# A change to a kernel

A Trainium2 kernel in raw Bass. Each change is traced through the code before it is run; then its result is given, and at the end why.

## The inputs

From the reference program:

~~~python
D_MODEL = 1024
BATCH = 1
SEQ = 256
DEPTH = 2
DEC_BATCH = 1
DEC_SEQ = 256
PAST_LEN = 128
N_EVEN = (DEPTH + 1) // 2
N_ODD = DEPTH // 2
ALPHA = (2.0 * DEPTH) ** 0.25
BETA = (8.0 * DEPTH) ** -0.25
LN_EPS = 1e-5
D_FF = 2816
CONV_W = 4
CONV_PAD_LEFT = 2
ML_WIDTH = D_MODEL
ML_HEADS = 4
ML_DH = ML_WIDTH // ML_HEADS
ML_QKV_BLOCK = 4
ML_NBLK = ML_WIDTH // ML_QKV_BLOCK
ML_CHUNK = 128
LRU_WIDTH = D_MODEL
LRU_BLOCKS = 16
LRU_BDIM = LRU_WIDTH // LRU_BLOCKS
LRU_C = 8.0
HG_HEADS = 8
HG_DH = 128
HG_WIDTH = HG_HEADS * HG_DH
HG_CHUNK = 16
RET_HEADS = 4
RET_DK = 256
RET_DV = 256
RET_QK_WIDTH = RET_HEADS * RET_DK
RET_WIDTH = RET_HEADS * RET_DV
RET_CHUNK = 128
ROPE_BASE = 10000.0
EVEN_SIZES = [ML_WIDTH, ML_WIDTH, LRU_WIDTH, LRU_WIDTH]
ODD_SIZES = [HG_WIDTH] * 5 + [RET_QK_WIDTH, RET_QK_WIDTH, RET_WIDTH, RET_WIDTH]
EVEN_IN = sum(EVEN_SIZES)
ODD_IN = sum(ODD_SIZES)
kernel_name = 'hybrid_bidir_mlstm_rglru_hgrn2_retnet_encoder'
~~~

The reference program's inputs, by name, type and shape:

~~~text
x_prompt: float32 [1, 256, 1024]
x_sample: float32 [1, 256, 1024]
ffn_a_w_in: float32 [2, 1024, 5632]
ffn_a_w_out: float32 [2, 2816, 1024]
ffn_b_w_in: float32 [2, 1024, 5632]
ffn_b_w_out: float32 [2, 2816, 1024]
ln_g: float32 [2, 3, 1024]
ln_b: float32 [2, 3, 1024]
ev_w_in: float32 [1, 1024, 4096]
ev_w_out: float32 [1, 2048, 1024]
ml_conv_w: float32 [1, 4, 1024]
ml_conv_b: float32 [1, 1024]
ml_wq: float32 [1, 256, 4, 4]
ml_wk: float32 [1, 256, 4, 4]
ml_wv: float32 [1, 256, 4, 4]
ml_w_ig: float32 [1, 2, 3072, 4]
ml_b_ig: float32 [1, 2, 4]
ml_w_fg: float32 [1, 2, 3072, 4]
ml_b_fg: float32 [1, 2, 4]
ml_norm_g: float32 [1, 1024]
lru_conv_w: float32 [1, 4, 1024]
lru_conv_b: float32 [1, 1024]
lru_w_a: float32 [1, 2, 16, 64, 64]
lru_b_a: float32 [1, 2, 1024]
lru_w_x: float32 [1, 2, 16, 64, 64]
lru_b_x: float32 [1, 2, 1024]
lru_lambda: float32 [1, 2, 1024]
od_w_in: float32 [1, 1024, 9216]
od_w_out: float32 [1, 2048, 1024]
hg_lb_logits: float32 [2, 1024]
hg_norm_g: float32 [1, 1024]
ret_norm_g: float32 [1, 1024]
~~~

## The kernel

This version passes the check below. Parts that the changes do not touch are left out, as marked.

~~~python
from contextlib import ExitStack
import concourse.bass as bass
import numpy as np
from concourse import mybir
F32 = mybir.dt.float32
F32R = mybir.dt.float32r
U8 = mybir.dt.uint8
ALU = mybir.AluOpType
ACT = mybir.ActivationFunctionType
P = 128
SEQS, L = 2, 256
T = SEQS * L
SB = L // P
NB = SEQS * SB
D = 1024
KD = D // P
FF = 2816
FT = FF // P
KH = FT // 2
DEPTH = 2
ALPHA = (2.0 * DEPTH) ** 0.25
EPS = 1e-5
IN_SLOTS, OUT_SLOTS = 2 * FT, 2 * KD
EV_SLOTS, OD_SLOTS = 5 * KD, 10 * KD
NH = 4
HT = 2
HG = 8
LEVELS = 7
BY_ACT = (0, 2, 4, 6)
BY_DVE = tuple(k for k in range(KD) if k not in BY_ACT)
SUB_POOL = (4, 5, 6, 7)
LOW_DVE = (4, 7)
# ... lines 33 to 38 stand in the diff
                  ("lb", 2 * KD), ("hg_g", KD), ("ret_g", KD)):
    VEC[_name] = sum(n for _, n in VEC.values()), _n
NV = sum(n for _, n in VEC.values())
CON = {}
for _name, _n in (("ident", P), ("mean_d", P), ("mean_256", P), ("ones", P), ("tri", 2 * L), ("bd", 32),
                  ("mean_128", P)):
    CON[_name] = sum(n for _, n in CON.values()), _n
NC = sum(n for _, n in CON.values())
NO = 2 * L + NH * 3 * P
def build(nc, a):
    off = [(nc.sbuf_base + 63) // 64 * 64]
    def at(name, shape, dt, where):
        return nc.alloc_sbuf_tensor_at(name, shape, dt, offset=where)
    def size(shape, dt):
        n = 1
        for s in shape[1:]:
            n *= s
        return (n * (1 if dt == U8 else 4) + 31) // 32 * 32
    def sb(name, shape, dt=F32, area=off):
        t = at("sb_" + name, shape, dt, area[0])
        area[0] += size(shape, dt)
        assert area[0] <= nc.sbuf_usable_end, (name, area[0], nc.sbuf_usable_end)
        return t
    w4 = sb("w4", [P, 3, KD, 4])
    wf = sb("wf", [P, 2, KD, 4, NH])
    off[0] = (off[0] + 511) // 512 * 512
    x = sb("x", [P, KD, T])
    xh = sb("xh", [P, KD, T], F32R)
    xl = sb("xl", [P, KD, T], F32R)
    raw = sb("raw", [P, 2, KH * P])
    wh = sb("wh", [P, 2, KH * P], F32R)
    wl = sb("wl", [P, 2, KH * P], F32R)
    con = sb("con", [P, NC - P])
    mean_r = sb("mean_r", [P, P], F32R)
# ... lines 73 to 79 stand in the diff
    gT = sb("gT", [P, 2, NB, NH])
    odd_area = [off[0]]
# ... lines 82 to 89 stand in the diff
    fa = [free]
    hh = sb("hh", [P, FT, T], F32R, fa)
    hl = sb("hl", [P, FT, T], F32R, fa)
    sg = sb("sg", [P, 2, T], F32, fa)
    hf = sb("hf", [P, 2, T], F32, fa)
    lt = at("sb_lt", [P, 4, T], F32, fa[0] - 4 * T * 4)
# ... lines 96 to 101 stand in the diff
    yB = ma[0]
    yhB = sb("yhB", [P, KD, T], F32R, ma)
    ylB = sb("ylB", [P, KD, T], F32R, ma)
    q_all = at("sb_q_all", [P, KD, T], F32, free)
    k_all = at("sb_k_all", [P, KD, T], F32, free + KD * T * 4)
    tmp = ma[0]
    va = [tmp]
    vT = sb("vT", [P, NB, D], F32, va)
    e0 = [ev_area[0] - 4 * T * 4]
    cc = sb("cc", [P, T], F32, e0)
    cv = sb("cv", [P, SEQS, L], F32, e0)
    gw = sb("gw", [P, 2, P], F32, e0)
    bd = sb("bd", [P, 3, P], F32, e0)
    assert e0[0] <= ev_area[0]
    e1 = [va[0]]
    gf = at("sb_gf", [NH, 2, T], F32, ev_area[0] - 2 * T * 4)
    th = sb("th", [P, 2, 2, T], F32, e1)
    la = sb("la", [P, 2, T], F32, e1)
    lgl = sb("lgl", [P, T], F32, e1)
    e1[0] += 256
    e2 = [e1[0]]
# ... lines 123 to 127 left out
    g1 = sb("g1", [NH, 2, T], F32, e2)
    g2 = sb("g2", [NH, 2, T], F32, e2)
# ... lines 130 to 168 left out
    def vc(name, i, n=1):
        return vec[:, bass.ds(VEC[name][0] + i, n)]
# ... lines 171 to 179 left out
    def spread(ap, B):
        return ap[:, :, :, None].to_broadcast([P, 2, T // (2 * B), B])
    with ExitStack() as ctx:
        ps = ctx.enter_context(nc.psum_tensor("ps", [P, 8, T], F32))
        def sem(name):
            return ctx.enter_context(nc.semaphore("s_" + name))
        const_in, odd_in, out_done = sem("const_in"), sem("odd_in"), sem("out_done")
        x_in = [[sem(f"x_in{q}_{k}") for k in range(0, KD, 2)] for q in range(SEQS)]
        raw_in, bd_in = [sem("raw_in0"), sem("raw_in1")], sem("bd_in")
        hi_done, lo_done, w_used = sem("hi_done"), sem("lo_done"), sem("w_used")
        prep_d, prep_a = sem("prep_d"), sem("prep_a")
        step_done = sem("step_done")
        y_done, mean_mm, sum_done, sq_done = sem("y_done"), sem("mean_mm"), sem("sum_done"), sem("sq_done")
        centre_in, mean_r_in = sem("centre_in"), sem("mean_r_in")
        var_mm, var_in, rstd_done = sem("var_mm"), sem("var_in"), sem("rstd_done")
        half_mm = sem("half_mm")
        msq_done, mean_ev, sub_done, sub_pool = sem("msq_done"), sem("mean_ev"), sem("sub_done"), sem("sub_pool")
        x_dve, x_act, xh_done, xl_pool, xl_dve = (sem(n) for n in ("x_dve", "x_act", "xh_done", "xl_pool", "xl_dve"))
        scaled = sem("scaled")
        silu_done, glu_done, h_done = sem("silu_done"), sem("glu_done"), sem("h_done")
# ... lines 200 to 207 stand in the diff
            sem(n) for n in ("den_mm", "abs_done", "dmax_done", "att_done", "z_done"))
        pv_mm, hv_done, hsq_done = (sem(n) for n in ("pv_mm", "hv_done", "hsq_done"))
        hvar_mm, hvar_in, hrstd_done = sem("hvar_mm"), sem("hvar_in"), sem("hrstd_done")
        mix_done = sem("mix_done")
        lzero, lu_ev, lx_done, lg_mm, gelu_done, lt_done = (
            sem(n) for n in ("lzero", "lu_ev", "lx_done", "lg_mm", "gelu_done", "lt_done"))
        la_done, lw_done, lsq_done, lix_done = (
            sem(n) for n in ("la_done", "lw_done", "lsq_done", "lix_done"))
        a_sig, a_i, a_q, a_kq, a_g, a_vt_mm, a_vt = (
            sem(n) for n in ("a_sig", "a_i", "a_q", "a_kq", "a_g", "a_vt_mm", "a_vt"))
        a_diag_mm, a_diag, a_cp, a_lv_mm, a_up, a_pred = (
            sem(n) for n in ("a_diag_mm", "a_diag", "a_cp", "a_lv_mm", "a_up", "a_pred"))
        a_off_mm, a_off, a_pv, a_sq, a_var, a_vin, a_rstd = (
            sem(n) for n in ("a_off_mm", "a_off", "a_pv", "a_sq", "a_var", "a_vin", "a_rstd"))
        r_q, r_k, rv_ev, rg_ev, rvt_mm, rvt_ev, rqk_mm, ratt_done, rz_ev, rz_done = (
            sem(n) for n in ("r_q", "r_k", "rv_ev", "rg_ev", "rvt_mm", "rvt_ev", "rqk_mm", "ratt_done", "rz_ev",
                             "rz_done"))
        rsq_done = sem("rsq_done")
        kinds = ["ffn", "even", "ffn", "ffn", "odd", "ffn"]
        own = {"ffn": IN_SLOTS, "even": EV_SLOTS, "odd": OD_SLOTS}
# ... lines 228 to 318 left out
        def _(pool):
            pool.sem_inc(lo_done, 2)
            def lo(kt, sl):
                pool.wait_ge(hi_done, sl.n + 3)
                n = kt * P
                pool.tensor_tensor(wl[:, sl.par, 0:n], raw[:, sl.par, 0:n], wh[:, sl.par, 0:n].bitcast(F32),
                                   ALU.subtract).then_inc(lo_done, 1)
# ... lines 326 to 329 left out
                    for j in range(1, 3):
                        lo(kt, Slot(n0, i, 2, j))
                lo(kt, Slot(n0, n // 2 - 1, 2, 1))
                if last:
                    lo(last, Slot(n0, n // 2 - 1, 2, 2))
            def low_of_x(n, q, tiles):
                g = SEQS * n + q
                for k in tiles:
                    pool.wait_ge(xh_done, KD * g + k + 1)
                    if n and k in BY_ACT:
                        pool.wait_ge(x_act, len(BY_ACT) * (g - SEQS) + upto(BY_ACT, k))
                    pool.tensor_tensor(xl[:, k, part(q)], x[:, k, part(q)], xh[:, k, part(q)].bitcast(F32),
                                       ALU.subtract).then_inc(xl_pool, 1)
            def centre(ln):
                pool.wait_ge(mean_ev, ln + 1)
                pool.wait_ge(sq_done, KD * ln + KD - 1)
                for k in SUB_POOL:
                    pool.tensor_tensor(x[:, k, part(0)], x[:, k, part(0)], lt[:, 1, part(0)],
                                       ALU.subtract).then_inc(sub_pool, 1)
            for q in range(SEQS):
                lo(KD, Slot(0, 0, 2, q))
# ... lines 351 to 357 stand in the diff
                if kind == "ffn":
                    los(IN_SLOTS, KD, n0, KH, begun=True)
                    los(OUT_SLOTS, KH, n0 + IN_SLOTS, 0)
                elif kind == "even":
                    los(EV_SLOTS, KD, n0, KD, begun=True)
                    los(KD, KD, n0 + EV_SLOTS, KD if more else 0)
                else:
                    los(OD_SLOTS, KD, n0, KD, begun=True)
                    los(KD, KD, n0 + OD_SLOTS, KD if more else 0)
                centre(st)
                if more:
                    if kind == "ffn":
                        lo(KD, Slot(stages[st + 1][1], 0, 2, 0))
                        low_of_x(st + 1, 0, LOW_POOL[:3])
                    else:
                        low_of_x(st + 1, 0, LOW_POOL[:1])
                    lo(KD, Slot(stages[st + 1][1], 0, 2, 1))
                    low_of_x(st + 1, 0, LOW_POOL[3:] if kind == "ffn" else LOW_POOL[1:])
                    low_of_x(st + 1, 1, LOW_POOL)
        @block.tensor
        def _(pe):
# ... lines 379 to 584 left out
            def even(n0, st, rest):
# ... lines 586 to 598 left out
                def inner(t):
# ... lines 600 to 614 left out
                    mm.then_inc(vt_mm, 1)
# ... lines 616 to 642 left out
                                               q_all[:, HT * h + z, q * L:(q + 1) * L],
                                               start=z == 0, stop=z == HT - 1)
                    mm.then_inc(qk_mm, 1)
                pe.wait_ge(rows_a, 7)
                pe.wait_ge(q_ev, KD)
                pe.wait_ge(k_ev, KD)
                keys_queries(0)
                pe.wait_ge(g_done, 1)
                for d in range(2):
                    for b in range(NB):
                        o = (d * NB + b) * NH
                        mm = pe.transpose(ps[:, 4, o:o + NH], gi[:, d, b * P:(b + 1) * P], ident[0:NH, 0:NH])
                mm.then_inc(gT_mm, 1)
                def early_out(f, ks=None):
                    def y_b(k):
                        if f == 0 and k in (0, KD - 1):
                            pe.wait_ge(mix_done, KD - (k == 0))
                        return yhB[:, k, :]
                    proj(EV_F_BANKS[f], KD, sl(EV_F[f]), y_b, lambda k: ylB[:, k, :], ks=ks)
                pe.wait_ge(vt_ev, KD)
                for h in range(NH):
# ... lines 664 to 683 stand in the diff
                    elif h == 2:
                        pe.wait_ge(z_done, 3)
                        early_out(5)
                    else:
                        pe.wait_ge(z_done, 5)
                        of_x(0, sl(EV_Z[3, 0]))
                    for d, E in enumerate((Ef, Eb)):
                        pe.wait_ge(s_done, 2 * h + d + 1)
                        for q in range(SEQS):
                            pe.matmul(ps[:, 2 + d, q * L:(q + 1) * L], cn("ones"), E[:, q, 0:L], start=True, stop=False)
                            o = q * L + (P if d == 0 else 0)
                            mm = pe.matmul(ps[:, 2 + d, o:o + P], cn("ones"), E[:, q, L:L + P], start=False, stop=True)
                        mm.then_inc(den_mm, 1)
                    if h == 0:
                        early_out(1)
                    elif h == 1:
                        pe.wait_ge(part_in, 3)
                        early_out(4)
                    elif h == 2:
                        pe.wait_ge(z_done, 4)
                        of_x(0, sl(EV_Z[2, 0]))
# ... lines 705 to 915 left out
            for st, (kind, n0, fi) in enumerate(stages):
                if kind == "ffn":
                    ffn_in(fi, n0, st, rest)
                    if st == 0:
                        pe.wait_ge(const_in, 16 * 8)
                        pe.wait_ge(mean_r_in, 1)
# ... lines 922 to 934 left out
                            return y_h[:, k, :]
                        return tile
                    if kind == "even":
                        pe.wait_ge(dmax_done, 2 * NH)
                        pe.wait_ge(part_in, KD - 1)
                    else:
                        pe.wait_ge(hv_done, 2 * NH)
                    rest = out_phase(st, n0 + own[kind], KD, [(y, lambda k: y_l[:, k, :])])
            for k in sorted(rest):
                rest[k]()
        @block.scalar
        def _(act):
            def split(kt, sl):
                act.wait_ge(raw_in[sl.par], 16 * (sl.half + 1))
                act.wait_ge(w_used, sl.n + 1)
                act.activation(wh[:, sl.par, 0:kt * P], raw[:, sl.par, 0:kt * P], ACT.Copy).then_inc(hi_done, 1)
            def ln_and_exp():
                act.preload_act_table_set("natural_log_exp_and_others")
            def used(sl):
                act.wait_ge(w_used, sl.n + 3)
# ... lines 955 to 961 stand in the diff
                act.activation(sp[:, 1, :], sp[:, 1, :], ACT.Exp, scale=-1.0).then_inc(prep_a, 1)
                act.wait_ge(prep_a, 2)
                act.activation(sp[:, 1, :], sp[:, 1, :], ACT.Ln, bias=1.0).then_inc(prep_a, 1)
                act.wait_ge(prep_d, 1)
                act.activation(lb[:, 0:2, :], lb[:, 0:2, :], ACT.Exp).then_inc(prep_a, 1)
            def ffn(fi, n0, nxt, ln):
                def tile(i, b, after, begun=False):
                    if not begun:
                        split(KD, Slot(n0, i, 4, 2 * b + 1))
                    split(after, Slot(n0, i, 4, 2 * b + 2))
                    used(Slot(n0, i, 4, 2 * b))
                    act.wait_ge(glu_done, FT * fi + 2 * i + b + 1)
                    act.activation(sg[:, b, :], ps[:, 2 * b, :], ACT.Silu).then_inc(silu_done, 1)
                tile(0, 0, KD, begun=True)
                tile(0, 1, KD)
                with act.Fori(1, FT // 2 - 1) as i:
                    tile(i, 0, KD)
                    tile(i, 1, KD)
                tile(FT // 2 - 1, 0, KD)
                tile(FT // 2 - 1, 1, KH)
# ... lines 982 to 984 left out
            def out_splits(n0, kt, nxt, ln, n=OUT_SLOTS, begun=1):
                for j in range(begun, 5):
                    split(kt, Slot(n0, 0, 2, j))
                    if j == n // KD + 1:
                        act.wait_ge(y_done, YN * ln + 3)
                        act.activation(xh[:, 0, :], x[:, 0, :], ACT.Copy).then_inc(centre_in, 1)
# ... lines 991 to 996 left out
            def layer_norm(ln, kind):
# ... lines 998 to 1007 left out
                def rstd(q):
                    m = SEQS * ln + q
                    act.wait_ge(rstd_done, 2 * m + 1)
                    act.activation(ps[:, VAR_BANK[q], part(q)], lt[:, 3, part(q)], ACT.Exp, scale=-0.5).then_inc(rstd_done, 1)
                def tile(q, k):
# ... lines 1013 to 1020 left out
                    elif more:
                        act.wait_ge(x_dve, len(BY_DVE) * m + upto(BY_DVE, k))
                        act.activation(h_k, x_k, ACT.Copy).then_inc(xh_done, 1)
# ... lines 1024 to 1027 left out
                act.activation(lt[:, 1, part(0)], ps[:, MEAN_BANK[0], part(0)], ACT.Copy).then_inc(mean_ev, 1)
# ... lines 1029 to 1046 left out
            def head_rstd(c, r):
# ... lines 1048 to 1051 left out
                act.activation(r, r, ACT.Exp, scale=-0.5).then_inc(hrstd_done, 1)
            def even(n0):
                def sl(j):
                    return Slot(n0, 0, 2, j)
                def inner_out(t):
                    act.wait_ge(q_mm, t + 1)
                    act.activation(q_all[:, t, :], ps[:, QKV_BANKS[0], :], ACT.Copy).then_inc(q_ev, 1)
                    act.wait_ge(k_mm, t + 1)
                    act.activation(k_all[:, t, :], ps[:, QKV_BANKS[1], :], ACT.Copy, scale=1.0 / 16.0).then_inc(k_ev, 1)
                    act.wait_ge(vt_mm, t + 1)
                    act.activation(vT[:, :, t * P:(t + 1) * P], blocks(ps[:, QKV_BANKS[2], :]), ACT.Copy).then_inc(vt_ev, 1)
# ... lines 1063 to 1070 left out
                def decay(t):
                    act.wait_ge(lt_done, 4 * t + 2)
                    for d in range(2):
                        act.activation(la[:, d, :], th[:, 0, d, :], ACT.Exp,
# ... lines 1075 to 1081 left out
                def lru_in(t):
# ... lines 1083 to 1087 left out
                    act.activation(lum[:, :, 2:2 + L], seqs(ps[:, 1, :]), ACT.Copy).then_inc(lu_ev, 1)
                lru_in(0)
                for t in range(KD):
# ... lines 1091 to 1096 left out
                    else:
                        act.wait_ge(vt_mm, t)
                        act.wait_ge(c_lin, t)
                    act.activation(um[:, :, 2:2 + L], seqs(ps[:, 0, :]), ACT.Copy).then_inc(u_ev, 1)
# ... lines 1101 to 1125 left out
                        split(KD, sl(ev_g(t) + 2))
                ln_and_exp()
                act.wait_ge(lix_done, KD)
                act.wait_ge(vt_mm, KD)
                for d in range(2):
                    y = 32 * (2 * d + 1)
                    act.activation(gf[:, d, :], ps[y:y + NH, 6, :], ACT.Identity, bias=gb[y:y + NH, 0:1]).then_inc(rows_a, 1)
                act.wait_ge(rows_a, 2)
                act.activation(g1[:], gf[:], ACT.Abs).then_inc(rows_a, 1)
                act.wait_ge(rows_a, 3)
                act.activation(g1[:], g1[:], ACT.Exp, scale=-1.0).then_inc(rows_a, 1)
                act.wait_ge(rows_a, 4)
                act.activation(g2[:], g1[:], ACT.Ln, bias=1.0).then_inc(rows_a, 1)
                for d in range(2):
                    y = 64 * d
                    act.activation(gi[:, d, :], ps[y:y + NH, 6, :], ACT.Identity, bias=gb[y:y + NH, 0:1]).then_inc(rows_a, 1)
                inner_out(KD - 1)
                split(KD, sl(EV_F[0]))
                gelu(KD - 1)
                split(KD, sl(EV_F[1]))
                act.wait_ge(gT_mm, 1)
# ... lines 1147 to 1158 stand in the diff
                slots = {0: (26, 27, 28), 1: (29, 30, 31, 32), 2: (33, 34, 35), 3: (36, 37, 38)}
                for h in range(NH):
                    for d, E in enumerate((Ef, Eb)):
                        act.wait_ge(t_done, 2 * h + d + 1)
                        act.activation(E[:], E[:], ACT.Exp).then_inc(e_done, 1)
                    if h >= 1:
                        act.wait_ge(att_done, h)
                    for d in range(2):
                        act.wait_ge(den_mm, 2 * h + d + 1)
                        act.activation(rec[:, d, :], ps[:, 2 + d, :], ACT.Abs).then_inc(abs_done, 1)
                    split(KD, sl(slots[h][0] + 2))
                    split(KD, sl(slots[h][1] + 2))
                    if h >= 1:
                        head_rstd(h - 1, rs[:])
                    if h >= 2:
                        act.wait_ge(mix_done, KD + h - 1)
                        gate(h, 0)
                        gate(h, 1)
                    split(KD, sl(slots[h][2] + 2))
                    if h == 1:
                        gate(h, 0)
                    act.wait_ge(pv_mm, h + 1)
                    act.activation(q_all[:, HT * h:HT * h + HT, :], ps[:, 2:4, :], ACT.Square).then_inc(hsq_done, 1)
                    act.activation(k_all[:, HT * h:HT * h + HT, :], ps[:, 2:4, :], ACT.Copy).then_inc(hv_done, 1)
# ... lines 1183 to 1188 left out
            def odd(n0):
# ... lines 1190 to 1193 left out
                def value(h):
# ... lines 1195 to 1197 left out
                    act.activation(hi_[:], ps[:, 3, :], ACT.Copy).then_inc(a_i, 1)
# ... lines 1199 to 1218 left out
                def root(h):
# ... lines 1220 to 1222 left out
                    act.activation(hrs[:], hrs[:], ACT.Exp, scale=-0.5).then_inc(a_rstd, 1)
                def mix(h):
# ... lines 1225 to 1227 left out
                    act.activation(hvt[:], blocks(ps[:, 3, :]), ACT.Copy).then_inc(a_vt, 1)
                    for l in range(LEVELS):
# ... lines 1230 to 1236 left out
                        act.activation(halves(KQ_l, 1 << l)[0], halves(Lo[:], 1 << l)[0], ACT.Copy)
                        act.activation(halves(KQ_l, 1 << l)[1], halves(Up[:], 1 << l)[1], ACT.Copy).then_inc(a_cp, 1)
                        if l == 0:
                            ahead(od_slot(h, 0))
                        elif l == 2:
                            ahead(od_slot(h, 1))
                            act.activation(rv[:], ps[:, 4, :], ACT.Copy).then_inc(rv_ev, 1)
# ... lines 1244 to 1247 left out
                        elif l == 4:
                            ahead(od_slot(h, 3))
                            act.activation(gst[:, h, :], ps[:, 3, :], ACT.Copy).then_inc(rg_ev, 1)
                            act.wait_ge(rvt_mm, h + 1)
                            act.activation(vst[:, h, :, :], blocks(ps[:, 4, :]), ACT.Copy).then_inc(rvt_ev, 1)
# ... lines 1253 to 1264 left out
                    act.activation(hat[:, 1, :, :], blocks(ps[:, 5, :]), ACT.Copy).then_inc(a_off, 1)
# ... lines 1266 to 1277 left out
                def ret(r):
# ... lines 1279 to 1287 left out
                    act.activation(rhv[:], o, ACT.Copy).then_inc(hv_done, 1)
# ... lines 1289 to 1297 left out
            for q in range(SEQS):
                for k in range(KD):
                    act.wait_ge(x_in[q][k // 2], 16)
                    act.activation(xh[:, k, part(q)], x[:, k, part(q)], ACT.Copy).then_inc(xh_done, 1)
# ... lines 1302 to 1312 left out
                    out_splits(n0 + OD_SLOTS, KD, more, st, KD, 2)
                layer_norm(st, kind)
        @block.vector
        def _(dve):
            steps = [0]
            def step(ins, n=None):
                steps[0] += 1
                ins.then_inc(step_done, 1)
                dve.wait_ge(step_done, steps[0] + loop[0])
            loop = [0]
            class passes:
                def __init__(self, var, n, per):
                    self.var, self.n, self.per = var, n, per
                def __enter__(self):
                    loop[0], self.at = self.per * self.var, steps[0]
                def __exit__(self, *_):
                    assert steps[0] - self.at == self.per, (steps[0] - self.at, self.per)
                    steps[0] += self.per * (self.n - 1)
                    loop[0] = 0
            def constants():
                dve.wait_ge(const_in, 16 * 8)
                l0, l1 = vc("lb", 0, KD), vc("lb", KD, KD)
                step(dve.tensor_tensor(lb[:, 2, :], l0, l1, ALU.max))
                dve.tensor_copy(pmask[:], mask_f[:])
                dve.tensor_tensor(lb[:, 0, :], l0, lb[:, 2, :], ALU.subtract)
                dve.tensor_tensor(lb[:, 1, :], l1, lb[:, 2, :], ALU.subtract).then_inc(prep_d, 1)
                dve.tensor_scalar(hbias[:], vec[:, bass.ds(VEC["b_a"][0], 4 * KD)], 0.5, None, ALU.mult)
                dve.wait_ge(prep_a, 3)
                step(dve.tensor_scalar(sp[:, 2, :], vc("lam", 0, 2 * KD), -1.0, 0.0, ALU.mult, ALU.max))
                step(dve.tensor_tensor(sp[:, 0, :], sp[:, 2, :], sp[:, 1, :], ALU.add))
                dve.tensor_scalar(sp[:, 1, :], sp[:, 0, :], -4.0, None, ALU.mult)
                dve.tensor_scalar(sp[:, 2, :], sp[:, 0, :], 2.0, None, ALU.mult)
                dve.wait_ge(prep_a, 4)
                step(dve.tensor_tensor(lb[:, 2, :], lb[:, 0, :], lb[:, 1, :], ALU.add))
                step(dve.reciprocal(lb[:, 2, :], lb[:, 2, :]))
                step(dve.tensor_tensor(lb[:, 0, :], lb[:, 1, :], lb[:, 2, :], ALU.mult))
                step(dve.tensor_scalar(lb[:, 1, :], lb[:, 0, :], -1.0, 1.0, ALU.mult, ALU.add))
                part_of = (wgr[:, 0, :, :], wgr[:, 1, :, :], wf[:, 1, :, :, :].rearrange("p t y h -> p t (y h)"))
                for j in range(3):
                    step(dve.tensor_tensor(wgp[:], wgs[:, j, :, :, :], w4[:, j, :, None, :].to_broadcast(
                        [P, KD, 4 * NH, 4]), ALU.mult))
                    step(dve.tensor_reduce(part_of[j], wgp[:], mybir.AxisListType.X, ALU.add))
                step(dve.scalar_tensor_tensor(wf[:, 0, :, :, :].rearrange("p t y h -> p t (y h)"), part_of[1], 1.0 / 16.0,
                                              part_of[0], ALU.mult, ALU.add))
            def ffn(fi, n0):
                n_ = FT // 2
                with dve.Fori(0, n_) as i, passes(i, n_, 2):
                    for b in range(2):
# ... lines 1361 to 1368 left out
                        dve.tensor_tensor(hl[:, bass.ds(j, 1), :].rearrange("p a t -> p (a t)"), hf[:, b, :],
                                          hh_j.bitcast(F32), ALU.subtract).then_inc(h_done, 1)
            def residual(ln, n0, per):
# ... lines 1372 to 1384 left out
                dve.tensor_tensor(x[:, 0, :], x[:, 0, :], c, ALU.subtract)
                step(dve.tensor_tensor(x[:, 1, :], x[:, 1, :], c, ALU.subtract))
# ... lines 1387 to 1390 left out
                def from_c(x_k):
                    if per == 2:
                        return dve.scalar_tensor_tensor(x_k, x_k, ALPHA, c, ALU.mult, ALU.subtract)
                    return dve.tensor_tensor(x_k, x_k, c, ALU.subtract)
# ... lines 1395 to 1418 left out
            def layer_norm(ln, kind, slots):
# ... lines 1420 to 1428 left out
                def variance(q):
# ... lines 1430 to 1432 left out
                    dve.scalar_tensor_tensor(lt[:, 3, part(q)], ps[:, VAR_BANK[q], part(q)], EPS, lt[:, 0, part(q)],
                                             ALU.add, ALU.subtract).then_inc(var_in, 1)
                def sub(q, k):
                    x_k = x[:, k, part(q)]
                    dve.tensor_tensor(x_k, x_k, ps[:, MEAN_BANK[q], part(q)], ALU.subtract).then_inc(sub_done, 1)
# ... lines 1438 to 1477 left out
            def low_of_x(n, q, k):
# ... lines 1479 to 1482 left out
                dve.tensor_tensor(xl[:, k, part(q)], x[:, k, part(q)], xh[:, k, part(q)].bitcast(F32),
                                  ALU.subtract).then_inc(xl_dve, 1)
            def head_norm(c, bank, v, r, g, tile, z_, yh, yl):
# ... lines 1486 to 1495 left out
                dve.tensor_tensor(yl[:, bass.ds(tile, HT), :], v, y_h.bitcast(F32),
                                  ALU.subtract).then_inc(mix_done, 1)
# ... lines 1498 to 1512 left out
            def even(n0):
# ... lines 1514 to 1529 left out
                def recurrent_out(t):
# ... lines 1531 to 1534 left out
                    dve.tensor_tensor(ylB[:, t, :], ix[:, 0, :], yhB[:, t, :].bitcast(F32),
                                      ALU.subtract).then_inc(mix_done, 1)
# ... lines 1537 to 1541 left out
                def value_centre(h):
# ... lines 1543 to 1546 left out
                    step(dve.tensor_tensor(v, v, vmean[:, :, None].to_broadcast([P, NB, HT * P]), ALU.subtract))
                lru_conv(0)
                for t in range(KD):
                    if t >= 1:
                        dve.wait_ge(vt_mm, t)
                    for j in range(3):
                        dve.tensor_tensor(bd[:, j, :].rearrange("p (b d) -> p b d", d=4),
                                          w4[:, j, t, None, :].to_broadcast([P, 32, 4]),
                                          cn("bd")[:, :, None].to_broadcast([P, 32, 4]), ALU.mult)
                    dve.tensor_copy(gw[:].rearrange("p c (y n) -> p c y n", y=4)[:, :, :, 0:NH],
                                    wf[:, :, t, :, :]).then_inc(bd_done, 1)
                    if t >= 1:
                        dve.wait_ge(c_done, t)
                    dve.wait_ge(u_ev, t + 1)
                    conv(um, cv, "ml_cw", None, t).then_inc(c_lin, 1)
                    dve.wait_ge(lt_done, 4 * t + 4)
                    dve.wait_ge(lx_done, t + 1)
                    x_ = lx[:].rearrange("p s t -> p (s t)")[:, None, :].to_broadcast([P, 2, T])
                    dve.scalar_tensor_tensor(ix, ix, 1.0, x_, ALU.add, ALU.mult).then_inc(lix_done, 1)
                    if t >= 2 and t % 2 == 0:
                        value_centre(t // 2 - 1)
                    dve.wait_ge(lix_done, t + 1)
                    if t < KD - 1:
                        lru_conv(t + 1)
                    scaled_input(t)
# ... lines 1572 to 1577 stand in the diff
                    for q in range(SEQS):
                        for d in range(2):
                            def way(t_):
                                return t_ if d == 0 else t_[:, ::-1]
                            c = slice(q * L, (q + 1) * L)
                            ins = dve.tensor_tensor_scan(way(dst[:, d, c]), d0(d, c, way), way(d1(d, c)), 0.0, op0, op1)
                    return ins
                ones = cn("ones")[0:NH, 0:1].to_broadcast([NH, L])
                step(scan(g2, lambda d, c, way: ones, lambda d, c: gf[:, d, c], ALU.mult, ALU.add))
                dve.wait_ge(rows_a, 7)
# ... lines 1588 to 1596 stand in the diff
                    dve.scalar_tensor_tensor(x[:, f, :], x[:, f, :], ALPHA, ps[:, EV_F_BANKS[f], :], ALU.mult,
                                             ALU.add).then_inc(part_in, 1)
                for h in range(NH):
                    for d, E in enumerate((Ef, Eb)):
                        dve.wait_ge(mb_mm, 2 * h + d + 1)
                        for q in range(SEQS):
                            own_, other = (0, 1) if d == 0 else (1, 0)
                            full, part = gT[:, d, q * SB + own_, h:h + 1], gT[:, d, q * SB + other, h:h + 1]
                            dve.scalar_tensor_tensor(E[:, q, 0:L], ps[:, 2 + d, q * L:(q + 1) * L], full,
                                                     tri[:, d * L:(d + 1) * L], ALU.add, ALU.min)
                            o = q * L + (P if d == 0 else 0)
                            m = 0 if d == 0 else L + P
                            ins = dve.scalar_tensor_tensor(E[:, q, L:L + P], ps[:, 2 + d, o:o + P], part,
# ... lines 1610 to 1615 stand in the diff
                    dve.wait_ge(qk_mm, h + 1)
                    for d, E in enumerate((Ef, Eb)):
                        dve.wait_ge(e_done, 2 * h + d + 1)
                        o1, o2 = (0, L + P) if d == 0 else (L, 0)
                        dve.tensor_tensor(E[:, :, 0:L], E[:, :, 0:L], ps[:, 6:8, o1:o1 + L], ALU.mult)
                        dve.tensor_tensor(E[:, :, L:L + P], E[:, :, L:L + P], ps[:, 6:8, o2:o2 + P],
                                          ALU.mult).then_inc(s_done, 1)
                    if h < NH - 1:
                        early_out((0, 3, 5)[h])
                    for d, E in enumerate((Ef, Eb)):
                        dve.wait_ge(abs_done, 2 * h + d + 1)
                        dve.tensor_tensor(rec[:, d, :], rec[:, d, :], ps[:, 4 + d, :], ALU.max).then_inc(dmax_done, 1)
                        dve.wait_ge(dmax_done, 2 * h + d + 1)
                        step(dve.reciprocal(rec[:, d, :], rec[:, d, :]))
                        r = seqs(rec[:, d, :])
                        if d == 0:
                            dve.tensor_tensor(att[:, :, 0, :], E[:, :, 0:L], r, ALU.mult)
                            step(dve.tensor_tensor(att[:, :, 1, P:L], E[:, :, L:L + P], r[:, :, P:L], ALU.mult))
                        else:
                            dve.tensor_tensor(att[:, :, 1, 0:P], E[:, :, 0:P], r[:, :, 0:P], ALU.mult)
                            dve.tensor_tensor(E[:, :, P:L], E[:, :, P:L], r[:, :, P:L], ALU.mult)
# ... lines 1637 to 1653 left out
            def odd(n0):
# ... lines 1655 to 1674 left out
                def out_of(h):
# ... lines 1676 to 1679 left out
                    dve.tensor_tensor(ylA[:, h, :], ho[:], yhA[:, h, :].bitcast(F32),
                                      ALU.subtract).then_inc(mix_done, 1)
# ... lines 1682 to 1686 left out
                def value_centre(r):
                    for z in range(HT):
                        v = vst[:, HT * r + z, :, :]
                        ins = dve.tensor_tensor(v, v, vmean[:, :, None].to_broadcast([P, NB, P]), ALU.subtract)
                    step(ins)
                def mix(h):
                    def pred(l):
                        dve.wait_ge(a_lv_mm, LEVELS * h + l + 1)
                        dve.copy_predicated(hat[:, 0, :, :], pmask[:, l, None, :].to_broadcast([P, NB, P]),
# ... lines 1696 to 1731 left out
                def rope(r, bank, dst, done, j):
# ... lines 1733 to 1738 left out
                    dve.tensor_tensor(dst[:, r % 2, 0, :], rt[:, 0, :], rt[:, 1, :], ALU.subtract)
# ... lines 1740 to 1791 left out
                    even(n0)
                else:
                    odd(n0)
                residual(st, n0 + own[kind], outs[kind] // KD)
                layer_norm(st, kind, n0 + own[kind] + outs[kind])
def _host_constants():
    s, t = np.arange(P)[:, None], np.arange(P)[None, :]
    con = np.zeros((P, NC), np.float32)
    def put(name, v):
        o, n = CON[name]
        con[:, o:o + n] = v
    put("ident", s == t)
    put("mean_d", 1.0 / D)
    put("mean_256", 1.0 / (HT * P))
    put("mean_128", 1.0 / P)
    put("ones", 1.0)
    tri = np.zeros((P, 2 * L), np.float32)
    tri[:, 0:P][s > t] = -1e30
    tri[:, L + P:][s < t] = -1e30
    put("tri", tri)
    put("bd", np.arange(P)[:, None] // 4 == np.arange(32)[None, :])
# ... lines 1813 to 1821 stand in the diff
    decay = np.zeros((NH, P, 3 * P))
    for h in range(NH):
        def both(diff):
            fwd = np.where(diff >= 0, np.exp(np.minimum(diff * lg[h], 0.0)), 0.0)
            bwd = np.where(diff <= 0, np.exp(np.minimum(-diff * lg[NH - 1 - h], 0.0)), 0.0)
            return (fwd + bwd) / np.sqrt(HT * P)
        decay[h] = np.concatenate([both((t - s) * 1.0 - P), both((t - s) * 1.0), both((t - s) * 1.0 + P)], 1)
    odc = np.concatenate([np.cos(ang), np.sin(ang), decay.transpose(1, 0, 2).reshape(P, -1)], 1).astype(np.float32)
    return con, pmask, sel, odc
def _layout(v):
    def cols(w):
        return np.asarray(w).reshape(-1, P).T
    def slots(w, kh, tiles):
        k, m = w.shape
        w = w.reshape(kh, k // P // kh, P, m // P, P).transpose(3, 0, 2, 1, 4)[tiles]
        return w.reshape(len(tiles) * kh, P, -1)
    v = {k: np.asarray(w) for k, w in v.items()}
    x_in = np.concatenate([v["x_prompt"][0], v["x_sample"][0]], 0).T.reshape(KD, P, T)
    ffn = [(v["ffn_a_w_in"][0], v["ffn_a_w_out"][0]), (v["ffn_b_w_in"][0], v["ffn_b_w_out"][0]),
           (v["ffn_a_w_in"][1], v["ffn_a_w_out"][1]), (v["ffn_b_w_in"][1], v["ffn_b_w_out"][1])]
    pairs = [t for j in range(FT) for t in (j, FT + j)]
# ... lines 1843 to 1848 left out
    ev = np.concatenate([ev[:3 * KD], z[0:2], f[0:5], z[2:4], f[5:6], z[4:8], f[6:8]])
# ... lines 1850 to 1860 left out
    od = np.concatenate([od[:at]] + [w for r in range(NH) for w in (od[at + 4 * r:at + 4 * r + 4], f[2 * r:2 * r + 2])])
    every = list(range(KD))
    con, pmask, sel, odc = _host_constants()
    vec = np.concatenate([cols(v[n]) for n in (
        "ln_g", "ln_b", "ml_conv_w", "ml_conv_b", "ml_norm_g", "lru_conv_w", "lru_conv_b", "lru_b_a", "lru_b_x",
        "lru_lambda", "hg_lb_logits", "hg_norm_g", "ret_norm_g")], 1)
    w4 = np.stack([v[n].reshape(KD, P, 4) for n in ("ml_wq", "ml_wk", "ml_wv")]).transpose(2, 0, 1, 3)
    wg = np.stack([v["ml_w_ig"][0, 0], v["ml_w_fg"][0, 0], v["ml_w_ig"][0, 1], v["ml_w_fg"][0, 1]], 1)
    wg = wg.reshape(3, KD, 32, 1, 4, 4 * NH).repeat(4, 3).reshape(3, KD, P, 4, 4 * NH).transpose(2, 0, 1, 4, 3)
    gb = np.zeros((P, 1), np.float32)
    for y, name in enumerate(("ml_b_ig", "ml_b_fg") * 2):
        gb[32 * y:32 * y + NH, 0] = v[name][0, y // 2]
    lru = np.stack([v["lru_w_a"][0, 0], v["lru_w_a"][0, 1], v["lru_w_x"][0, 0], v["lru_w_x"][0, 1]], 2)
    out = {
        "x_in": x_in, "con": con, "vec": vec, "pmask": pmask, "sel": sel, "odc": odc, "w4": w4,
        "wgs": wg, "gb": gb, "w_lru": lru,
        "w_in": np.concatenate([slots(w, 1, pairs) for w, _ in ffn]),
        "w_out": np.concatenate([slots(w, 2, every) for _, w in ffn]),
# ... lines 1879 to 1881 left out
    return {k: np.ascontiguousarray(w) for k, w in out.items()}
def kernel(**inputs):
# ... lines 1884 to 1893 left out
    return np.ascontiguousarray(y[0:1]), np.ascontiguousarray(y[1:2])
~~~

## The check

Each version is built for the chip and then run in the instruction-level simulator with its race detector on. The run must end, and the outputs must be finite and agree with the reference within bounds. A version can fail by a data race, a semaphore race, a deadlock, NaN or inf, wrong values, a read of memory that it has not written, or a refusal by the build. The simulator fills memory that was never written with NaN and refuses most reads of bytes that still belong to an earlier tile.

## Change 1, to the kernel above

~~~diff
--- before.py
+++ after.py
@@ -33,6 +33,7 @@
 LOW_POOL = tuple(k for k in range(KD) if k not in LOW_DVE)
 YN = KD + 1
 PAD = 3
+LOW = 32
 VEC = {}
 for _name, _n in (("ln_g", 6 * KD), ("ln_b", 6 * KD), ("ml_cw", 4 * KD), ("ml_cb", KD), ("ml_g", KD),
                   ("lru_cw", 4 * KD), ("lru_cb", KD), ("b_a", 2 * KD), ("b_x", 2 * KD), ("lam", 2 * KD),
@@ -73,7 +74,7 @@
     vec = sb("vec", [P, NV])
     pmask = sb("pmask", [P, LEVELS, P], U8)
     gb = sb("gb", [P, 1])
-    sel = sb("sel", [NH, NH, P])
+    sel = sb("sel", [LOW + NH, NH, P], F32R)
     sp = sb("sp", [P, 3, 2 * KD])
     hbias = sb("hbias", [P, 4 * KD])
     lb = sb("lb", [P, 3, KD])
@@ -82,8 +83,8 @@
     odc = sb("odc", [P, NO], F32, odd_area)
     vmean = sb("vmean", [P, NB], F32, odd_area)
     ev_area = [off[0]]
-    negM = sb("negM", [NH, 2, T], F32, ev_area)
-    thr = sb("thr", [NH, 2, T], F32, ev_area)
+    negM = sb("negM", [LOW + NH, 2, T], F32R, ev_area)
+    thr = sb("thr", [LOW + NH, 2, T], F32R, ev_area)
     mask_f = at("sb_mask_f", [P, LEVELS, P], F32, off[0])
     mean_f = at("sb_mean_f", [P, P], F32, off[0] + LEVELS * P * 4)
     free = (max(odd_area[0], ev_area[0]) + 511) // 512 * 512
@@ -96,6 +97,7 @@
     wgs = sb("wgs", [P, 3, KD, 4 * NH, 4], F32, fa)
     wgp = sb("wgp", [P, KD, 4 * NH, 4], F32, fa)
     wgr = sb("wgr", [P, 2, KD, 4 * NH], F32, fa)
+    sel_f = sb("sel_f", [LOW + NH, NH, P], F32, fa)
     ma = [free]
     yhA = sb("yhA", [P, KD, T], F32R, ma)
     ylA = sb("ylA", [P, KD, T], F32R, ma)
@@ -200,8 +202,8 @@
         um_zero, u_ev, c_lin, c_done, bd_done = sem("um_zero"), sem("u_ev"), sem("c_lin"), sem("c_done"), sem("bd_done")
         q_mm, k_mm, q_ev, k_ev = (sem(n) for n in ("q_mm", "k_mm", "q_ev", "k_ev"))
         vt_mm, vt_ev = sem("vt_mm"), sem("vt_ev")
-        rows_a, g_done, marg_done, thr_done, gT_mm, gT_ev = (
-            sem(n) for n in ("rows_a", "g_done", "marg_done", "thr_done", "gT_mm", "gT_ev"))
+        rows_a, g_done, negM_done, marg_done, thr_done, thr_zero, thr_hi, thr_lo, gT_mm, gT_ev = (
+            sem(n) for n in ("rows_a", "g_done", "negM_done", "marg_done", "thr_done", "thr_zero", "thr_hi", "thr_lo", "gT_mm", "gT_ev"))
         mb_mm, part_in, qk_mm, t_done, e_done, s_done = (
             sem(n) for n in ("mb_mm", "part_in", "qk_mm", "t_done", "e_done", "s_done"))
         den_mm, abs_done, dmax_done, att_done, z_done = (
@@ -351,7 +353,7 @@
                 low_of_x(0, q, LOW_POOL)
             pool.dma_start(con[:], a["con"][:, 0:NC - P]).then_inc(const_in, 16)
             pool.dma_start(mean_f[:], a["con"][:, NC - P:NC]).then_inc(const_in, 16)
-            for t, name in ((vec, "vec"), (mask_f, "pmask"), (w4, "w4"), (wgs, "wgs"), (gb, "gb"), (sel, "sel")):
+            for t, name in ((vec, "vec"), (mask_f, "pmask"), (w4, "w4"), (wgs, "wgs"), (gb, "gb"), (sel_f, "sel")):
                 pool.dma_start(t[:], a[name]).then_inc(const_in, 16)
             for st, (kind, n0, fi) in enumerate(stages):
                 more = st < len(stages) - 1
@@ -664,20 +666,22 @@
                     if h >= 1:
                         pe.wait_ge(hv_done, h)
                     else:
-                        pe.wait_ge(marg_done, 1)
+                        pe.wait_ge(negM_done, 2)
                         pe.wait_ge(gelu_done, KD)
                     for d in range(2):
                         pe.matmul(ps[:, 2 + d, :], sel[:, h, :], negM[:, d, :], start=True, stop=True).then_inc(mb_mm, 1)
+                    def margin():
+                        for d in range(2):
+                            pe.matmul(ps[:, 4 + d, :], sel[:, h, :], thr[:, d, :], start=True, stop=True)
                     if h >= 1:
                         pe.wait_ge(dmax_done, 2 * h)
-                    else:
-                        pe.wait_ge(thr_done, 1)
-                        pe.wait_ge(gT_ev, 1)
-                    for d in range(2):
-                        pe.matmul(ps[:, 4 + d, :], sel[:, h, :], thr[:, d, :], start=True, stop=True)
+                        margin()
                     if h == 0:
                         pe.wait_ge(z_done, 2)
                         early_out(0)
+                        pe.wait_ge(thr_lo, 1)
+                        pe.wait_ge(gT_ev, 1)
+                        margin()
                     elif h == 1:
                         pe.wait_ge(part_in, 2)
                         early_out(3)
@@ -955,7 +959,8 @@
             def constants():
                 act.wait_ge(const_in, 16 * 8)
                 act.activation(mean_r[:], mean_f[:], ACT.Copy).then_inc(mean_r_in, 1)
-                act.wait_ge(mean_r_in, 1)
+                act.activation(sel[:], sel_f[:], ACT.Copy).then_inc(mean_r_in, 1)
+                act.wait_ge(mean_r_in, 2)
                 lam = vc("lam", 0, 2 * KD)
                 act.activation(sp[:, 1, :], lam, ACT.Abs).then_inc(prep_a, 1)
                 act.wait_ge(prep_a, 1)
@@ -1147,12 +1152,14 @@
                 act.activation(gT[:].rearrange("p d b h -> p (d b h)"), ps[:, 4, 0:2 * NB * NH],
                                ACT.Copy).then_inc(gT_ev, 1)
                 act.wait_ge(marg_done, 1)
-                act.activation(thr[:], g1[:], ACT.Exp).then_inc(thr_done, 1)
+                act.activation(g2[:], g2[:], ACT.Exp).then_inc(thr_done, 1)
+                act.wait_ge(thr_done, 1)
+                act.wait_ge(thr_zero, 1)
+                act.activation(thr[0:NH, :, :], g2[:], ACT.Copy).then_inc(thr_hi, 1)
                 def gate(h, z):
                     used(sl(EV_Z[h, z]))
                     bank = 1 if (h, z) == (1, 0) else 0 if (h, z) == (1, 1) else z
                     act.activation(zs[h % 2][:, z, :], ps[:, bank, :], ACT.Sigmoid).then_inc(z_done, 1)
-                act.wait_ge(thr_done, 1)
                 gate(0, 0)
                 gate(0, 1)
                 ln_and_exp()
@@ -1572,6 +1579,8 @@
                     scans(t)
                     if t < KD - 1:
                         recurrent_out(t)
+                dve.wait_ge(vt_mm, KD)
+                step(dve.memset(negM[:].bitcast(F32), 0.0))
                 dve.wait_ge(rows_a, 5)
                 step(dve.scalar_tensor_tensor(gf[:], gf[:], 0.0, g2[:], ALU.min, ALU.subtract))
                 def scan(dst, d0, d1, op0, op1):
@@ -1588,9 +1597,13 @@
                 dve.tensor_tensor(gi[:], gi[:], g2[:], ALU.subtract).then_inc(g_done, 1)
                 dve.wait_ge(g_done, 1)
                 step(scan(g1, lambda d, c, way: way(gi[:, d, c]), lambda d, c: gi[:, d, c], ALU.max, ALU.max))
-                step(dve.tensor_scalar(negM[:], g1[:], -1.0, None, ALU.mult))
-                step(dve.tensor_tensor(g1[:], negM[:], g2[:], ALU.subtract))
-                dve.tensor_scalar(g1[:], g1[:], 88.0, None, ALU.min).then_inc(marg_done, 1)
+                m_hi, m_lo = negM[0:NH, :, :], negM[LOW:LOW + NH, :, :]
+                dve.tensor_scalar(m_hi, g1[:], -1.0, None, ALU.mult).then_inc(negM_done, 1)
+                dve.wait_ge(negM_done, 1)
+                dve.scalar_tensor_tensor(m_lo, g1[:], -1.0, m_hi.bitcast(F32), ALU.mult, ALU.subtract).then_inc(negM_done, 1)
+                step(dve.scalar_tensor_tensor(g2[:], g1[:], -1.0, g2[:], ALU.mult, ALU.subtract))
+                dve.tensor_scalar(g2[:], g2[:], 88.0, None, ALU.min).then_inc(marg_done, 1)
+                dve.memset(thr[:].bitcast(F32), 0.0).then_inc(thr_zero, 1)
                 dve.wait_ge(gT_ev, 1)
                 def early_out(f):
                     dve.wait_ge(w_used, Slot(n0, 0, 2, EV_F[f]).n + 3)
@@ -1610,6 +1623,9 @@
                                                            tri[:, m:m + P], ALU.add, ALU.min)
                         ins.then_inc(t_done, 1)
                     if h == 0:
+                        dve.wait_ge(thr_hi, 1)
+                        dve.tensor_tensor(thr[LOW:LOW + NH, :, :], g2[:], thr[0:NH, :, :].bitcast(F32),
+                                          ALU.subtract).then_inc(thr_lo, 1)
                         recurrent_out(KD - 1)
                     else:
                         square_sum(h - 1, q_all[:, HT * (h - 1):HT * h, :])
@@ -1813,9 +1829,9 @@
     pmask = np.zeros((P, LEVELS, P), np.float32)
     for l in range(LEVELS):
         pmask[:, l, :] = (s >> (l + 1) == t >> (l + 1)) & (s >> l != t >> l)
-    sel = np.zeros((NH, NH, P), np.float32)
+    sel = np.zeros((LOW + NH, NH, P), np.float32)
     for h in range(NH):
-        sel[h, h, :] = 1.0
+        sel[h, h, :] = sel[LOW + h, h, :] = 1.0
     half = HT * P // 2
     ang = np.arange(L, dtype=np.float64)[None, :] * 10000.0 ** (-np.arange(half, dtype=np.float64)[:, None] / half)
     lg = np.log(1.0 - 2.0 ** (-5.0 - np.arange(NH, dtype=np.float64)))
~~~

### Trace

1. Hunks in order.
 - `LOW = 32` is added.
 - `sel` becomes `[36, 4, 128]` F32R; `negM` and `thr` become `[36, 2, 512]` F32R.
 - `sel_f` F32, 2048 bytes, is appended to `fa`.
 - Semaphores `negM_done`, `thr_zero`, `thr_hi`, `thr_lo` are added.
 - The Pool DMA fills `sel_f` instead of `sel`.
 - PE: `mb` matmuls (banks 2, 3) wait `negM_done` 2; `margin()` (banks 4, 5) moves behind `early_out(0)` for h = 0.
 - ACT: `sel_f` copied to `sel`; `mean_r_in` reaches 2; `thr` high part written through `g2`.
 - DVE: `negM` and `thr` zeroed; high and low parts written at partitions 0 and 32; `g2` replaces `g1`.
 - Host: `sel` gains rows 32 to 35.

2. Space. `sel` stays 4·128·4 = 2048 bytes, `negM` and `thr` 4096 each, so `off` does not move. `fa` grows, so bytes are added, starting from a base of 0. `w4` 384 and `wf` 1024 round to 1536. `x`, `xh`, `xl` 49152; `raw`, `wh`, `wl` 33792: 84480. `con` 4224, `mean_r` 512, `vec` 264·4 = 1056, `pmask` 896, `gb` 32, `sel` 2048, `sp` 192, `hbias` 128, `lb` 96, `gT` 128: 93792. `odc` 8192 and `vmean` 32: 102016, so `free` = 102400. In `fa`: `hh`, `hl` 90112, `sg`, `hf` 8192, `wgs` 6144, `wgp` 2048, `wgr` 1024, `sel_f` 2048: 109568. The end is 211968, against about 208 KiB usable by the Trainium skill (SBUF page). Slack is about 1,000 bytes. A small base on top of that still fits; the exact `nc.sbuf_base` is not printed.

3. Who writes `sel` before PE reads it? `sel_f` is among eight DMAs, and ACT waits `const_in` 16·8 = 128: `con`, `mean_f`, `vec`, `mask_f`, `w4`, `wgs`, `gb`, `sel_f` are eight. ACT copies it to `sel`, increments `mean_r_in` to 2 and waits 2. PE first reads `sel` after `gelu_done` KD, an ACT increment behind that wait. Rows 4 to 31 are host zeros. PE's old wait `mean_r_in` 1 concerns only `mean_r`: can the second increment meet it first? The ScalarE queue is strict FIFO, and the `mean_r` copy is issued first. Ordered.

4. Is `sel_f` overwritten before its copy? It lies at `fa` +107520, past `hf`, and `lt` sits over `sg`/`hf`. Even-stage buffers could reach it, but DVE waits `prep_a`, incremented after `mean_r_in` 2, and ACT itself is past it. Closed for those printed.

5. Aliases of `negM`. `ev_area[0]` is `off[0]` + 8192, so `cc` is at +0, `cv` at +2048, `gw` at +4096, `bd` at +5120 to +6656, and `gf` at +4096. `negM` covers `cc` and `cv`, `thr` covers `gw`, `bd` and `gf`. Does the DVE memset of `negM` hit a live conv operand? `dve.wait_ge(vt_mm, KD)` precedes it, and `vt_mm` is set by the last inner matmul of tile 7, after those that read `cc` and behind PE's wait on `c_done` for ACT's read of `cv`. The conv bodies are partly left out. The mask and mean staging bytes, also there, were read before `prep_a`. Closed.

6. Aliases of `thr`. The memset of all 36 partitions covers `gf`. ACT's read of `gf` ends by `rows_a` 3, and DVE waited 5. DVE's own reads end in `step(scan(g2, ...))`. PE's reads of `gw`/`bd` ended at `vt_mm` 8. `thr_zero` then goes 1.

7. DVE arithmetic chain. `m_hi` = -`g1` rounded, `negM_done` 1, waited; `m_lo` = -`g1` - `m_hi`, `negM_done` 2. Inputs both start at partition 0, the output at 32: input quadrants agree, so the hang condition of the Trainium skill (VectorE page) is not met. `g2` = -`g1` - `g2` under `step`, then min 88 with `marg_done`. That equals the former margin. The memset of `negM` was stepped before `m_hi`, so no zero lands late. Matmul result is hi + lo over exact ones; rows 4 to 31 are 0·0, not NaN.

8. ACT chain. `marg_done` 1, Exp in place on `g2`, `thr_done` 1 waited, `thr_zero` 1 waited, Copy into `thr[0:4]`, `thr_hi` 1. DVE waits `thr_hi` 1, then writes `thr[32:36]` = `g2` - hi, `thr_lo` 1. exp(88) is about 1.65e38, below the fp32 maximum, so rounding stays finite.

9. `g2` now lives until the h = 0 subtraction, after `E` has been written. Does `Ef` or `Eb` share its bytes? Their allocations (lines 130 to 168) are left out; nothing printed shows an overlap. Left at that.

10. Deadlock by hand, h = 0. PE: `negM_done` 2, `mb_mm` 1 and 2, `z_done` 2, `early_out(0)`, whose tile 7 waits `mix_done` 8. DVE: `mb_mm`, both `E`, `t_done`, then `thr_hi`, then `recurrent_out(7)` giving `mix_done` 8. On the way to `thr_hi` ACT needs `gT_mm`, `marg_done` and `thr_zero`, all before the `mb` matmuls or from DVE earlier; `gate(0, *)` comes after. No cycle. Then PE waits `thr_lo` 1 and runs `margin()`.

11. Banks 4, 5. `gT` sits in bank 4, and `gT_ev` 1 still precedes `margin()`. Would `early_out(0)` be overwritten? Both orders have it and `margin` live together before DVE's `dmax` read, so its bank must already differ from 4 and 5. DVE reads banks 4 and 5 after `abs_done`, behind `den_mm`, issued after `margin()`. For h = 1 to 3 the `dmax_done` 2h wait stays in front. The later heads need no new wait on `thr`, since PE already passed `thr_lo`.

12. Operand legality. Both operands of each changed matmul are F32R with 36 partitions from 0, N = 512, one bank. The memsets write F32 views of F32R buffers with 0.0, which is exact in either type; the Trainium skill does not say whether a build objects to an F32 writer of such an operand. Printed lines show none that does.

13. Weighing. No ordered pair is broken and no row is left unwritten. The riskiest new access is the full `thr` memset over `gf`/`bd`/`gw`, closed by `dve.wait_ge(vt_mm, KD)` and the stepped scan. The remaining doubts are the slack of about 1,000 bytes, the F32 memset view and the hidden placement of `g2`. The forecast is a pass.

Verdict before the run: it passes the check (chance of passing: 73 in 100).

### Result

The version passed the check. It also gave the right result on a Trainium2 chip.

## Why change 1 passed

A near version read memory that it had not written, or went out of bounds:

~~~text
RuntimeError: Attempt to read data for sbuf tensor sb_negM_69 (id: 26) accessed memory that's potentially conflicting with
  - sb_cc_89 (line 52, 
~~~

From that version to this one:

~~~diff
--- before.py
+++ after.py
@@ -203,6 +203,6 @@
         q_mm, k_mm, q_ev, k_ev = (sem(n) for n in ("q_mm", "k_mm", "q_ev", "k_ev"))
         vt_mm, vt_ev = sem("vt_mm"), sem("vt_ev")
-        rows_a, g_done, negM_done, marg_done, thr_done, thr_hi, thr_lo, gT_mm, gT_ev = (
-            sem(n) for n in ("rows_a", "g_done", "negM_done", "marg_done", "thr_done", "thr_hi", "thr_lo", "gT_mm", "gT_ev"))
+        rows_a, g_done, negM_done, marg_done, thr_done, thr_zero, thr_hi, thr_lo, gT_mm, gT_ev = (
+            sem(n) for n in ("rows_a", "g_done", "negM_done", "marg_done", "thr_done", "thr_zero", "thr_hi", "thr_lo", "gT_mm", "gT_ev"))
         mb_mm, part_in, qk_mm, t_done, e_done, s_done = (
             sem(n) for n in ("mb_mm", "part_in", "qk_mm", "t_done", "e_done", "s_done"))
@@ -1155,4 +1155,5 @@
                 act.activation(g2[:], g2[:], ACT.Exp).then_inc(thr_done, 1)
                 act.wait_ge(thr_done, 1)
+                act.wait_ge(thr_zero, 1)
                 act.activation(thr[0:NH, :, :], g2[:], ACT.Copy).then_inc(thr_hi, 1)
                 def gate(h, z):
@@ -1341,5 +1342,4 @@
                 step(dve.tensor_tensor(lb[:, 2, :], l0, l1, ALU.max))
                 dve.tensor_copy(pmask[:], mask_f[:])
-                step(dve.memset(thr[:].bitcast(F32), 0.0))
                 dve.tensor_tensor(lb[:, 0, :], l0, lb[:, 2, :], ALU.subtract)
                 dve.tensor_tensor(lb[:, 1, :], l1, lb[:, 2, :], ALU.subtract).then_inc(prep_d, 1)
@@ -1580,4 +1580,6 @@
                     if t < KD - 1:
                         recurrent_out(t)
+                dve.wait_ge(vt_mm, KD)
+                step(dve.memset(negM[:].bitcast(F32), 0.0))
                 dve.wait_ge(rows_a, 5)
                 step(dve.scalar_tensor_tensor(gf[:], gf[:], 0.0, g2[:], ALU.min, ALU.subtract))
@@ -1602,4 +1604,5 @@
                 step(dve.scalar_tensor_tensor(g2[:], g1[:], -1.0, g2[:], ALU.mult, ALU.subtract))
                 dve.tensor_scalar(g2[:], g2[:], 88.0, None, ALU.min).then_inc(marg_done, 1)
+                dve.memset(thr[:].bitcast(F32), 0.0).then_inc(thr_zero, 1)
                 dve.wait_ge(gT_ev, 1)
                 def early_out(f):
~~~

The easiest place to break is the unused middle of the new 36-partition operands. PE reads `negM[:, d, :]` whole, but `m_hi` fills partitions 0 to 3 and `m_lo` 32 to 35. Partitions 4 to 31 are written, as `negM`, only by `step(dve.memset(negM[:].bitcast(F32), 0.0))`. Those bytes belong to `cc` (+0) and `cv` (+2048) during the even loop, so the memset must follow their last reader; `dve.wait_ge(vt_mm, KD)` does that.

The near version has no memset of `negM`. Its message says that a read of `sb_negM` met bytes of `sb_cc`; the reader is likely the `mb` matmul. The zero rows of `sel` do not excuse the read. The rule comes from the check: most reads of bytes still belonging to an earlier tile are refused.

`thr` had the same flaw in that version: it was zeroed in `constants()`, before `gw`, `bd` and `gf` used the same bytes. No separate message shows that. The passing version zeroes `thr` after the stepped scan, the last reader of `gf`, and ACT waits `thr_zero` before writing the high part.

The trace in hindsight. The forecast was right. 

Steps 5 to 7 decide it: the `negM` memset behind `vt_mm`, the `thr` memset behind `rows_a` 5 and the scan, and rows 4 to 31 giving 0·0. Step 13 ranks the `thr` memset as riskiest, while the near run failed on `negM`; step 5 had closed that one too.

Recounted: 93792, 102400, 109568 and 211968 bytes hold, with about 1,000 bytes left below about 208 KiB.

Left-out lines carried part of step 5 (the conv bodies), step 9 (where `Ef` and `Eb` lie) and step 11 (the bank of `early_out(0)`, inferred). The pass settles for the check the space, the F32 memset view of F32R buffers and the placement of `g2`.

To carry over. When a matmul operand is widened to hold parts at partitions 0 and 32, check that the partitions between are written under the operand's own name, after the last use of any buffer sharing those bytes and before the matmul. Zero rows in the other operand do not replace that write.
